# A change to a kernel

A Trainium2 kernel in raw Bass. Each change is traced through the code before it is run; then its result is given, and at the end why.

## The inputs

From the reference program:

~~~python
D_MODEL = 1024
BATCH = 1
SEQ = 512
DEPTH = 1
HEAD_DIM = 64
MOBA_HEADS = 8
MOBA_WIDTH = MOBA_HEADS * HEAD_DIM
MOBA_BLOCK = 256
MOBA_TOPK = 3
MOBA_Q_BLOCK = 64
ALIBI_MAX = 8.0
GLA_HEADS = 4
GLA_DK = 64
GLA_DV = 128
GLA_KEY_WIDTH = GLA_HEADS * GLA_DK
GLA_VAL_WIDTH = GLA_HEADS * GLA_DV
GLA_GATE_RANK = 16
GLA_GATE_TAU = 16.0
GLA_CHUNK = 64
MIX_WIDTH = MOBA_WIDTH + GLA_VAL_WIDTH
PROJ_WIDTH = 3 * MOBA_WIDTH + 2 * GLA_KEY_WIDTH + 2 * GLA_VAL_WIDTH + GLA_GATE_RANK
N_EXPERTS = 32
TOP_K = 4
D_EXPERT = D_MODEL
SWIGLU_ALPHA = 1.702
SWIGLU_LIMIT = 7.0
MOE_ROW_BLOCK = 128
PLE_DIM = 256
EPS = 1e-6
kernel_name = 'hybrid_moba_gla_moe_ple'
_drawn_inputs = setup_inputs
def setup_inputs(seed: int = 0) -> dict:
    key = jax.random.key(seed)
    ks = jax.random.split(key, 19)
    L = DEPTH
    def nrm(k, shape, scale):
        return jax.random.normal(k, shape, jnp.float32) * scale
    return {
        'x': nrm(ks[0], (BATCH, SEQ, D_MODEL), 1.0),
        'p': nrm(ks[1], (DEPTH, BATCH, SEQ, PLE_DIM), 1.0),
        'g_mix': 1.0 + nrm(ks[2], (L, D_MODEL), 0.01),
        'w_in': nrm(ks[3], (L, D_MODEL, PROJ_WIDTH), D_MODEL ** -0.5),
        'w_gla_gate': nrm(ks[4], (L, GLA_GATE_RANK, GLA_KEY_WIDTH), GLA_GATE_RANK ** -0.5),
        'b_gla_gate': nrm(ks[5], (L, GLA_KEY_WIDTH), 0.1),
        'g_gla_norm': 1.0 + nrm(ks[6], (L, GLA_DV), 0.01),
        'w_out': nrm(ks[7], (L, MIX_WIDTH, D_MODEL), MIX_WIDTH ** -0.5),
        'g_ffn': 1.0 + nrm(ks[8], (L, D_MODEL), 0.01),
        'w_router': nrm(ks[9], (L, D_MODEL, N_EXPERTS), D_MODEL ** -0.5),
        'b_router': nrm(ks[10], (L, N_EXPERTS), 0.01),
        'w1': nrm(ks[11], (L, N_EXPERTS, D_MODEL, 2 * D_EXPERT), D_MODEL ** -0.5),
        'b1': nrm(ks[12], (L, N_EXPERTS, 2 * D_EXPERT), 0.01),
        'w2': nrm(ks[13], (L, N_EXPERTS, D_EXPERT, D_MODEL), D_EXPERT ** -0.5),
        'b2': nrm(ks[14], (L, N_EXPERTS, D_MODEL), 0.01),
        'w_ple_gate': nrm(ks[15], (L, D_MODEL, D_MODEL), D_MODEL ** -0.5),
        'w_ple_proj': nrm(ks[16], (L, PLE_DIM, D_MODEL), PLE_DIM ** -0.5),
        'g_ple': 1.0 + nrm(ks[17], (L, D_MODEL), 0.01),
        'g_final': 1.0 + nrm(ks[18], (D_MODEL,), 0.01),
    }
def setup_inputs(seed=0):
    import zlib
    import numpy as np
    out = dict(_drawn_inputs(seed))
    spreads = {}
    factors = {'g_gla_norm': 12.562,
     'b1': 25.215,
     'b2': 96.544,
     'g_ple': 200.0,
     'g_final': 199.029,
     'g_mix': 2.981,
     'g_ffn': 11.529,
     'b_router': 13.264}
    for name, (base, spread) in spreads.items():
        noise = np.random.default_rng([zlib.crc32(name.encode()), seed]).standard_normal(out[name].shape)
        drawn = base * np.exp(spread * noise) if base else spread * noise
        out[name] = __import__('jax').numpy.asarray(drawn.astype(out[name].dtype))
    for name, factor in factors.items():
        out[name] = (out[name] * factor).astype(out[name].dtype)
    return out
~~~

## The kernel

This version passes the check below. Parts that the changes do not touch are left out, as marked.

~~~python
from contextlib import ExitStack
import concourse.bass as bass
from concourse import mybir
F32 = mybir.dt.float32
I32 = mybir.dt.int32
U32 = mybir.dt.uint32
U8 = mybir.dt.uint8
F32R = mybir.dt.float32r
ALU = mybir.AluOpType
ACT = mybir.ActivationFunctionType
AX = mybir.AxisListType
P = 128
SEQ = 512
D = 1024
NT = SEQ // P
NC = D // P
# ... lines 17 to 20 left out
RANK = 16
TAU = 16.0
NE = 32
# ... lines 24 to 30 stand in the diff
MAXFULL = (SEQ - 1) // CAP
LIMIT = 7.0
# ... lines 33 to 35 left out
NK = 12
STRIP = 32
# ... lines 38 to 47 stand in the diff
    with ctx:
        def sb(name, shape, dt=F32):
# ... lines 50 to 52 left out
        f_rows = nc.dram_tensor("f_rows", (SEQ, D), F32, kind="Internal").ap()
        def scope(*shapes):
            with ExitStack() as held_here:
                return [held_here.enter_context(nc.sbuf_tensor(name, shape, dt)) for name, shape, dt in shapes]
# ... lines 57 to 63 stand in the diff
            for s in shape:
                n *= s
            v = W[:, at:at + n]
# ... lines 67 to 69 left out
        xs = in_w(4096, NT, D)
# ... lines 71 to 82 left out
        gffn = W[:, 22528:23552]
        H = sb("H", [P, NT, D])
# ... lines 85 to 91 left out
        before = sb("before", [P, P])
# ... lines 93 to 130 left out
        slot_gate = sb("slot_gate", [P, 2 * NBLK])
# ... lines 132 to 144 left out
        _, wagh, wagl, _, PWl = scope(("skip1", [P, 3712], F32), ("wagh", [P, NC, RANK], F32R), ("wagl", [P, NC, RANK], F32R),
# ... lines 146 to 163 left out
        key, rnk, pos, off = (M[:, a:a + NE] for a in (3584, 3616, 3648, 3680))
        cmp3 = M[:, 2560:2560 + NE * NE].rearrange("p (b e) -> p b e", b=NE)
        oh_tok = M[:, 4640:5152].rearrange("p (a e) -> p a e", e=NE)
        BB, HID, selS, OH, _, BBS, HIDT, tok_rows, _, T1, T2, XG, XT, SIG, _, sel = scope(
# ... lines 168 to 171 left out
            ("XG", [CAP, D], F32), ("XT", [P, NC, CAP], F32), ("SIG", [P, NQ, 256], F32),
            ("skip6", [P, 8192], F32), ("sel", [P, P], F32R))
        def w_slot(k):
            return W[:, k * 2048:(k + 1) * 2048]
        TL, = scope(("TL", [P, 9728], F32))
# ... lines 177 to 183 stand in the diff
        slot_tok, GT = gst[0:CAP, :], gst[CAP:P, :]
        ps = ctx.enter_context(nc.psum_tensor("ps", [P, 8, 512], F32))
# ... lines 186 to 195 left out
        w_in_s = [sem(f"w_slot_in{k}") for k in range(NK)]
# ... lines 197 to 268 left out
        pp_out = sem("pp_out")
        ple_scaled = sem("ple_scaled")
# ... lines 271 to 278 left out
        w1_used = sem("w1_used")
        w2_used = sem("w2_used")
# ... lines 281 to 291 left out
        comb_added = sem("comb_added")
        count_ready = sem("count_ready")
        gate_hi_out = sem("gate_hi_out")
# ... lines 295 to 298 left out
        slot_gates_out = sem("slot_gates_out")
# ... lines 300 to 306 left out
        y_tile_out = sem("y_tile_out")
        gple_in = sem("gple_in")
        gfin_in = sem("gfin_in")
        gate_split = sem("gate_split")
# ... lines 311 to 324 left out
        GRP_GATE = 9
        GRP = {"qk_g": 11, "v_g": 15, "q": 19, "k": 23, "ktok": 27, "r": 29, "v": 33}
# ... lines 327 to 333 stand in the diff
        dbase = [0, 128, 384, 768]
# ... lines 335 to 352 stand in the diff
                load_chunk(sp, k, e)
        def load_w2(sp, b, e):
            for j in range(4):
                sp.wait_ge(w2_used, (b - 1) * 4 + (j + 1))
                load_chunk(sp, NC + j, e)
        def load_gate(sp, g):
            sp.dma_start(w_slot(g).rearrange("p (c n) -> p c n", c=2),
                         w_ple_gate[0, 256 * g:256 * (g + 1), :].rearrange("(c p) n -> p c n", p=P)).then_inc(w_in_s[g], 16)
        def tail_parts(t):
            return [(0, D)] if t < NT - 1 else [(0, 512), (512, D)]
        def extra_count(eng):
            return eng.value_load(tab[0:1, NBLK:NBLK + 1], min_val=0, max_val=NEXTRA)
        block = ctx.enter_context(nc.Block())
        @block.sync
        def _(sp):
# ... lines 368 to 412 left out
            load_chunk(sp, 11, 0)
# ... lines 414 to 418 left out
            with sp.Fori(0, n + (NE - 2)) as i:
                b = i + 2
                before_e = sp.value_load(tab[0:1, bass.ds(b - 1, 1)], min_val=0, max_val=NE - 1)
                e = sp.value_load(tab[0:1, bass.ds(b, 1)], min_val=0, max_val=NE - 1)
# ... lines 423 to 432 stand in the diff
                sp.wait_ge(o_ready, t + 1)
                sp.dma_start(out[0, t * P:(t + 1) * P, :], OUTB[:, t % 2]).then_inc(o_stored[t % 2], 16)
# ... lines 435 to 437 left out
        def _(pool):
            made = [0]
            def link(ins):
                made[0] += 1
                ins.then_inc(pool_step, 1)
                pool.wait_ge(pool_step, made[0])
# ... lines 444 to 497 left out
            def gather(b):
# ... lines 499 to 501 left out
                pool.indirect_dma_start(XG[0:rows], None, f_rows,
                                        bass.IndirectOffsetOnAxis(ap=row_of[0:rows, b:b + 1].bitcast(U32), axis=0),
# ... lines 504 to 508 left out
            def ple_rstd(t):
                pool.wait_ge(pp_ss, t + 1)
                link(pool.tensor_scalar(ss[:, 5:6], ss[:, 7:8], 1.0 / D, EPS, ALU.mult, ALU.add))
                pool.tensor_tensor(rstd[:, 5:6], ss[:, 5:6], mhalf[:, 0:1], ALU.pow).then_inc(pp_rs, 1)
                pool.wait_ge(pp_rs, t + 1)
            pool.memset(selS[:].bitcast(F32), 0.0).then_inc(pair_ready, 1)
            gather(1)
            ple_rstd(0)
            pool.wait_ge(slot_gates, 1)
            pool.iota(tok_rows[:], [[1, SEQ]], base=-SEQ, channel_multiplier=0, allow_small_or_imprecise_dtypes=True).then_inc(tok_row_ready, 1)
            def scale_ple(i):
                t, w = i // GPARTS, D // GPARTS
# ... lines 521 to 527 stand in the diff
                    pool.wait_ge(tab_ready, 1)
# ... lines 529 to 540 stand in the diff
        @block.scalar
        def _(act):
# ... lines 543 to 550 left out
            act.activation(wagh[:], wag[:], ACT.Copy).then_inc(wag_hi, 1)
            act.wait_ge(turned_out, 1)
            for g in range(NC):
                act.wait_ge(proj, g + 1)
                act.activation(aTh[:, g], ps[:, g], ACT.Copy, scale=vc[:, g:g + 1]).then_inc(proj_out, 1)
            def upper(i):
                act.wait_ge(wst_in[0], 16 * (i + 1))
                for k in range(4):
                    if i == 0:
                        act.wait_ge(xs_ready, NT)
                    elif k < 3:
# ... lines 562 to 564 left out
                    act.activation(PWh[:, 2 * k:2 * k + 2], wst[:, 0, 2 * k:2 * k + 2], ACT.Copy).then_inc(p_hi, 1)
                    if i == 0 and k == 2:
                        evac(GRP_AG, agT)
            def evac(g, dst, scale=1.0):
                act.wait_ge(proj, g + 1)
                act.activation(dst, ps[0:dst.shape[0], g % 4], ACT.Copy, scale=scale).then_inc(proj_out, 1)
# ... lines 571 to 602 left out
            for hp in range(2):
                act.wait_ge(proj, GRP["ktok"] + hp + 1)
                act.activation(ktok[:, :, hp * P:(hp + 1) * P], ps[:, (GRP["ktok"] + hp) % 4].rearrange("p (t f) -> p t f", t=NT),
                               ACT.Copy).then_inc(proj_out, 1)
            for t in range(NT):
# ... lines 608 to 615 left out
                act.activation(rg[:, t], ps[:, g % 4], ACT.Copy).then_inc(sig_r, 1)
# ... lines 617 to 621 left out
            def late_values(t):
                act.wait_ge(proj, GRP["v"] + t + 1)
                act.activation(v_[:, t], ps[:, LATE_BANK[t]], ACT.Copy).then_inc(proj_out, 1)
# ... lines 625 to 629 left out
            def pt_copy(u):
# ... lines 631 to 634 left out
                act.activation(PTs[:, u % 2, 0:n], ps[:, 6 + u % 2, 0:n], ACT.Copy).then_inc(pt_out, 1)
# ... lines 636 to 643 left out
            for t in range(NT):
# ... lines 645 to 664 left out
                act.activation(actT[:, 0:4, t * P:(t + 1) * P], ps[:, 0].rearrange("p (c q) -> p c q", c=4), ACT.Copy).then_inc(tm_out, 1)
# ... lines 666 to 670 left out
            act.activation(BB[:], b1raw, ACT.Copy).then_inc(bb_hi, 1)
# ... lines 672 to 677 left out
            def ple_square(t):
                act.wait_ge(pp_done, t + 1)
                act.activation(pleo[:, t], ple_rows(t), ACT.Square, accum_out=ss[:, 7:8]).then_inc(pp_ss, 1)
            def ple_scale(t):
                act.wait_ge(pp_rs, t + 1)
                act.activation(pleo[:, t], ple_rows(t), ACT.Copy, scale=rstd[:, 5:6]).then_inc(pp_out, 1)
            def choose_bias(b, small, first=False, second=False):
# ... lines 685 to 692 left out
                act.activation(dst[0:2 * NE, 0:rows], pair[0:2 * NE, bass.ds(b, 1)].to_broadcast([2 * NE, rows]), ACT.Copy).then_inc(sel_ready, 1)
                act.activation(dst[2 * NE:P, rows:P], pair[2 * NE:P, bass.ds(b, 1)].to_broadcast([2 * NE, P - rows]), ACT.Copy).then_inc(sel_ready, 1)
# ... lines 695 to 698 left out
            def hidden_out(b, small):
                if small:
                    act.wait_ge(th_done, b * 2 + 2)
                    four = ps[:, 7].rearrange("p (f q) -> p f q", f=4)
                    act.activation(HIDT[:, 0:4, 0:SMALL], four[:, :, 0:SMALL], ACT.Copy).then_inc(hid_out6, 1)
                    act.activation(HIDT[:, 4:8, 0:SMALL], four[:, :, SMALL:P], ACT.Copy).then_inc(hid_out7, 1)
# ... lines 705 to 708 left out
                act.activation(HIDT[:, 6:8, 2 * STRIP:CAP], six[:, :, CAP:P], ACT.Copy).then_inc(hid_out6, 1)
                act.wait_ge(th_done, b * 2 + 2)
                act.activation(HIDT[:, 0:4, :], ps[:, 7].rearrange("p (f q) -> p f q", f=4)[:, :, 0:CAP], ACT.Copy)
                act.activation(HIDT[:, 6:8, 0:2 * STRIP].rearrange("p s (g t) -> p g s t", g=2),
                               ps[:, 7].rearrange("p (g s q) -> p g s q", g=2, s=2)[:, :, :, CAP:P], ACT.Copy).then_inc(hid_out7, 1)
            def store_y(b, small, first=False):
# ... lines 715 to 717 left out
                act.activation(gcol[0:rows], slot_gate[0:rows, bass.ds(b, 1)], ACT.Copy).then_inc(gcol_ready, 1)
                act.wait_ge(gcol_ready, b + 1)
                act.wait_ge(w2_used, b * 4 + 4)
                if not first:
                    act.wait_ge(comb_done, b * 4)
                if small:
                    act.activation(YH[:, 0:512], ps[:, 3], ACT.Copy, scale=gcol[:]).then_inc(y_hi, 1)
# ... lines 725 to 727 left out
            def expert_block(b, last, this, next, ple=None, second=False):
                choose_bias(b + 1, next, second=second)
                if second:
                    act.wait_ge(bb_ready, 2)
                    act.wait_ge(gd_ready, 1)
                    act.activation(BBS[0:2 * NE], BB[0:2 * NE, 0:2].bitcast(F32), ACT.Copy)
                    act.activation(BBS[2 * NE:P, 0], BB[0:2 * NE, 2].bitcast(F32), ACT.Copy)
                    act.activation(BBS[2 * NE:P, 1], BB[2 * NE:P, 0].bitcast(F32), ACT.Copy).then_inc(bb_ready, 1)
                if ple is not None:
                    ple_square(ple)
                    ple_scale(ple)
                sigmoid(b, this)
                hidden_out(b, this)
                store_y(b - 1, last, second)
            choose_bias(0, False, True)
            for i, (bank, c0, c1) in enumerate(((5, 0, 5), (6, 5, NC))):
                act.wait_ge(xt_done, i + 1)
                act.activation(XT[:, c0:c1], ps[:, bank, 0:(c1 - c0) * CAP].rearrange("p (c j) -> p c j", j=CAP), ACT.Copy).then_inc(xt_out, 1)
# ... lines 746 to 748 left out
            ple_square(0)
            ple_scale(0)
# ... lines 751 to 783 stand in the diff
                    if t >= 2 and i == 0:
                        act.wait_ge(o_stored[t % 2], 16 * (t // 2))
                    act.activation(OUTB[:, t % 2, lo:hi], H[:, t, lo:hi], ACT.Square, accum_out=sst[:, t + i:t + i + 1]).then_inc(h3_ss, 1)
            def h2_turned(t):
                for i in range(2):
                    act.wait_ge(h2t_done, 2 * t + i + 1)
                    if t >= 2:
# ... lines 791 to 797 stand in the diff
                a = 4 - 2 * (t % 2)
# ... lines 799 to 807 left out
        def _(pe):
# ... lines 809 to 835 left out
            for i, (name, _) in enumerate(CH):
                if name == "r":
# ... lines 838 to 845 left out
                    for c in range(7):
                        t, r = c // 2, GC * (c % 2)
                        bank, at = 4 + c % 2 + 2 * (t // 2), 256 * (t % 2)
# ... lines 849 to 882 left out
            def mix_out(t, n, c):
                last_tile = t == NT - 1
                first_c, last_c = (4, 3) if last_tile and n == 0 else (0, NC - 1)
                bank = 5 - n if last_tile else 3
# ... lines 887 to 1034 left out
            def ple_tile(t, parts=(0, 1)):
                if t >= 2:
                    pe.wait_ge(pp_out, t)
                for n in parts:
                    for c in range(2):
                        last = pe.matmul(ps[:, PLE_BANKS[t][n]], pT[:, c, t * P:(t + 1) * P], wpp[:, c, n * 512:(n + 1) * 512],
                                         start=(c == 0), stop=(c == 1))
                if parts[-1] == 1:
                    last.then_inc(pp_done, 1)
# ... lines 1044 to 1048 left out
            def turn_gates():
                pe.wait_ge(gd_ready, 1)
                pe.wait_ge(pp_out, 1)
# ... lines 1052 to 1054 left out
            def turn_x(b, wait_six):
                pe.wait_ge(xg_in, b * 16 + 16)
                for c in range(NC):
                    bank, at = X_PLACE[c]
# ... lines 1059 to 1063 left out
            def add_b1(b, small, first=False, third=False):
# ... lines 1065 to 1071 left out
                for r in range(2 if small else NQ):
                    if small:
# ... lines 1074 to 1077 left out
            def w1_chunk(b, k, small):
                pe.wait_ge(w_in_s[k], b * 16 + 16)
                if k == 0:
                    pe.wait_ge(xt_out, b * 2 + 2)
                for r in range(2 if small else NQ):
                    for q in range(4):
                        g, n = strip_small(r, q) if small else strip(r, q)
                        last = pe.matmul(ps[STRIP * q:STRIP * (q + 1), r], XT[:, k, STRIP * g:STRIP * (g + 1)],
# ... lines 1086 to 1092 stand in the diff
                    if first:
                        pe.wait_ge(gt_out, 1)
                        pe.wait_ge(pp_out, 1)
                    elif final:
                        pe.wait_ge(y_hi, b)
# ... lines 1098 to 1110 stand in the diff
                        bank, at = Y_PLACE[r]
# ... lines 1112 to 1118 stand in the diff
                flat = HID[:].rearrange("p r n -> p (r n)")
                pe.wait_ge(hid_ready, b + 1)
                if small:
# ... lines 1122 to 1127 left out
                pe.wait_ge(xt_out, 4 if first else b * 2 + 2)
                for i, f in enumerate((4, 5, 0, 1, 2, 3)):
# ... lines 1130 to 1147 stand in the diff
                        rows, cols = (slice(h * SMALL, (h + 1) * SMALL), slice(0, 512)) if small else (slice(0, CAP), slice(h * 512, (h + 1) * 512))
                        last = pe.matmul(ps[:, bank + h], OH[rows, to], y[rows, cols], start=(m == 0), stop=(m == 1))
                last.then_inc(comb_done, 1)
            def expert_block(b, last, this, ple=None, older=None):
# ... lines 1152 to 1161 stand in the diff
                if ple is not None:
                    pe.wait_ge(pp_out, ple + 1)
                turn_hidden(b, this)
                turn_x(b + 1, not this)
            pe.wait_ge(pt2_out, 2)
            pe.wait_ge(lg_out, NT)
            ple_tile(0, (0,))
# ... lines 1169 to 1174 left out
            ple_tile(0, (1,))
# ... lines 1176 to 1183 left out
                    turn_gates()
            for j in range(4):
# ... lines 1186 to 1202 stand in the diff
                if j == 0:
                    pe.wait_ge(lin_clip, n + NE)
                elif j == 1:
                    pe.wait_ge(xt_out, (n + NE) * 2 + 2)
# ... lines 1207 to 1212 stand in the diff
                        pe.wait_ge(last_out, 3)
                        pe.wait_ge(comb_added, (n + (NE - 1)) * 4)
                    last = pe.matmul(ps[:, Y_BANK[t] + i], gst[:, t * P:(t + 1) * P], rows_b2[:, i * 512:(i + 1) * 512], start=True, stop=True)
                last.then_inc(y_tile, 1)
            pe.wait_ge(slot_tok_ready, 1)
            for t in range(2):
                last_rows_tile(t)
            def turn_h2(t):
                pe.wait_ge(y_tile_out, t + 1)
                for i in range(2):
                    if t >= 1:
                        pe.wait_ge(h2l_out, 2 * t - 1 + i)
                    for c in range(4):
# ... lines 1226 to 1256 stand in the diff
        def _(dve):
            made = [0]
            def link(ins):
                made[0] += 1
                ins.then_inc(dve_step, 1)
                dve.wait_ge(dve_step, made[0])
            def mean(i, src):
                return dve.tensor_scalar(ss[:, i:i + 1], src, 1.0 / D, EPS, ALU.mult, ALU.add)
# ... lines 1265 to 1288 left out
            dve.memset(pair[:, NBLK:NTAB], 0.0).then_inc(pair_ready, 1)
# ... lines 1290 to 1322 left out
            for c in range(7):
                bank, at = 4 + c % 2 + 2 * (c // 4), 256 * ((c // 2) % 2)
                if c >= 1:
                    dve.wait_ge(st_ready, 2 * c)
                for hp in range(2):
                    dve.scalar_tensor_tensor(out=st[:, c + 1, hp], in0=st[:, c, hp], scalar=eG[:, hp, c * GC + GC - 1:c * GC + GC],
                                             in1=ps[:, bank, at + hp * P:at + (hp + 1) * P], op0=ALU.mult, op1=ALU.add).then_inc(st_ready, 1)
# ... lines 1330 to 1335 left out
            def add_mix(t, n, bank=3):
# ... lines 1337 to 1339 left out
                dve.tensor_tensor(H[:, t, n * 512:(n + 1) * 512], H[:, t, n * 512:(n + 1) * 512], ps[:, bank], ALU.add).then_inc(h_ready, 1)
# ... lines 1341 to 1406 left out
            def clamp(b, small, first=False):
                nq = 2 if small else NQ
                dve.wait_ge(w1_used, b * NC + NC)
# ... lines 1410 to 1424 left out
            def x_out(b, small):
                rows = SMALL if small else CAP
                for i, (bank, c0, c1) in enumerate(((5, 0, 5), (6, 5, NC))):
                    dve.wait_ge(xt_done, b * 2 + (i + 1))
                    dve.tensor_copy(XT[:, c0:c1, 0:rows],
                                    ps[:, bank, 0:(c1 - c0) * CAP].rearrange("p (c j) -> p c j", j=CAP)[:, :, 0:rows]).then_inc(xt_out, 1)
            def y_strips(out_sem):
                for r in range(NQ):
                    bank, at = Y_PLACE[r]
                    ins = dve.tensor_copy(YR[STRIP * r:STRIP * (r + 1), 768:D], ps[CAP:P, bank, at:at + 256])
                    if out_sem is y_moved or r == NQ - 1:
                        ins.then_inc(out_sem, 1)
            def split_y(b, small, first=False):
# ... lines 1438 to 1444 stand in the diff
                dve.tensor_copy(gcol2[0:rows], slot_gate[0:rows].rearrange("p (h b) -> p h b", h=2)[:, :, bass.ds(b, 1)]).then_inc(y_moved, 1)
                dve.wait_ge(y_moved, b * 6 + 1)
                dve.tensor_scalar(OH[0:rows], tok_rows[0:rows], gcol2[0:rows, 1:2], None, ALU.is_equal).then_inc(y_moved, 5 if small else 1)
                dve.wait_ge(w2_used, b * 4 + 4)
                if small:
# ... lines 1450 to 1455 left out
                dve.tensor_scalar(YH[0:CAP, 768:D], YR[:, 768:D], gcol2[0:CAP, 0:1], None, ALU.mult).then_inc(y_moved, 1)
                dve.wait_ge(y_moved, b * 6 + 6)
                dve.scalar_tensor_tensor(out=YL[0:CAP, 768:D], in0=YR[:, 768:D], scalar=gcol2[0:CAP, 0:1], in1=YH[0:CAP, 768:D].bitcast(F32),
                                         op0=ALU.mult, op1=ALU.subtract)
                dve.wait_ge(y_hi, b + 1)
# ... lines 1461 to 1473 stand in the diff
                split_y(b - 1, last, second)
# ... lines 1475 to 1477 left out
            def experts_of(t0, t1):
                a = slice(t0 * TOPK, t1 * TOPK)
# ... lines 1480 to 1483 left out
            def token_rows(t0, t1):
                for t in range(t0, t1):
                    a = slice(t * TOPK, (t + 1) * TOPK)
                    ins = dve.tensor_scalar(oh_tok[:, a], oh[:, a], tok[:, t:t + 1], None, ALU.mult)
                link(ins)
            def ranks(t0, t1, src):
                for t in range(t0, t1):
                    a = slice(t * TOPK, (t + 1) * TOPK)
                    ins = dve.tensor_tensor(prod[:, a], oh[:, a], src[:, t:t + 1].to_broadcast([P, TOPK, NE]), ALU.mult)
                link(ins)
                a = slice(t0 * TOPK, t1 * TOPK)
# ... lines 1495 to 1529 left out
            def rows_from(sums, dst):
                link(dve.tensor_scalar(none[:, 0:dst.shape[1]], sums, 0.0, tok[0:CAP, NT:NT + 1], ALU.is_equal, ALU.mult))
                return dve.scalar_tensor_tensor(out=dst, in0=sums, scalar=float(SEQ), in1=none[:, 0:dst.shape[1]], op0=ALU.add, op1=ALU.add)
# ... lines 1533 to 1538 left out
            for i in range(2):
                rows = slice((2 * i + 1) * NE, (2 * i + 2) * NE)
# ... lines 1541 to 1547 left out
            link(dve.scalar_tensor_tensor(out=key, in0=cnt[:], scalar=float(NE), in1=it_b[:, 0:NE], op0=ALU.mult, op1=ALU.add))
            link(dve.tensor_scalar(key[:, 0:2], it_b[:, 0:2], -100.0, None, ALU.add))
# ... lines 1550 to 1558 stand in the diff
            link(dve.tensor_scalar(off, off, float(CAP - SMALL), None, ALU.mult))
            link(dve.tensor_tensor(key, cnt[:], off, ALU.add))
# ... lines 1561 to 1565 left out
            link(dve.tensor_tensor(xbase[:], xbase[:], pos, ALU.subtract))
            link(dve.tensor_scalar(xbase[:], xbase[:], float(NE - 1), None, ALU.add))
            link(dve.tensor_tensor(xcmp, it_b[:, 0:NEXTRA].unsqueeze(2).to_broadcast([P, NEXTRA, NE]),
                                   xend[:].unsqueeze(1).to_broadcast([P, NEXTRA, NE]), ALU.is_ge))
            link(dve.tensor_reduce(tabf[:, NE:NBLK], xcmp, AX.X, ALU.add))
            link(dve.tensor_tensor(cmp3, it_b[:, 0:NE].unsqueeze(2).to_broadcast([P, NE, NE]), pos.unsqueeze(1).to_broadcast([P, NE, NE]),
# ... lines 1572 to 1574 left out
            link(dve.tensor_scalar(tabf[:, NE:NBLK], tabf[:, NE:NBLK], float(NE - 1), None, ALU.min))
            link(dve.tensor_scalar(tabf[:, NBLK:NBLK + 1], xend[:, NE - 1:NE], 0.0, None, ALU.add))
            dve.tensor_copy(tab[:], tabf[0:1, :]).then_inc(count_ready, 1)
            dve.tensor_scalar(pair[:, 2:NBLK], tabf[:, 2:NBLK], own[:, 0:1], None, ALU.is_equal).then_inc(pair_ready, 1)
            link(dve.tensor_tensor(Jm, Jm, off.unsqueeze(1).to_broadcast([P, NT, NE]), ALU.add))
# ... lines 1580 to 1587 left out
            link(dve.tensor_tensor(Jm, Jm, off.unsqueeze(1).to_broadcast([P, NT, NE]), ALU.subtract))
# ... lines 1589 to 1599 left out
            link(dve.tensor_tensor(tables[:, :, 0:NBLK], it_b[:, 0:NBLK].unsqueeze(1).to_broadcast([P, A, NBLK]),
                                   Bs[:].unsqueeze(2).to_broadcast([P, A, NBLK]), ALU.is_equal))
            for t in range(NT):
                a = slice(t * TOPK, (t + 1) * TOPK)
                pr = dve.tensor_scalar(tables[:, a, NBLK:2 * NBLK], tables[:, a, 0:NBLK], tok[:, t:t + 1], None, ALU.mult)
            link(pr)
            link(dve.tensor_tensor(tables[:, :, 0:NBLK], tables[:, :, 0:NBLK], gates.to_broadcast([P, A, NBLK]), ALU.mult))
            dve.tensor_tensor(ohJ, it_j[:].unsqueeze(1).to_broadcast([P, A, CAP]), Js[:].unsqueeze(2).to_broadcast([P, A, CAP]),
                              ALU.is_equal).then_inc(gate_oh, 1)
# ... lines 1609 to 1615 stand in the diff
            n = extra_count(dve)
            dve.tensor_copy(last_slot[:, 0:1], slot_gate[0:CAP, bass.ds(n + (NBLK + NE - 1), 1)]).then_inc(last_ready, 1)
            dve.tensor_copy(last_slot[:, 1:2], slot_gate[0:CAP, bass.ds(n + (NE - 1), 1)]).then_inc(last_ready, 1)
            dve.wait_ge(tok_row_ready, 1)
            dve.wait_ge(last_ready, 2)
            dve.tensor_scalar(slot_tok, tok_rows[0:CAP], last_slot[:, 0:1], last_slot[:, 1:2], ALU.is_equal, ALU.mult).then_inc(slot_tok_ready, 1)
# ... lines 1622 to 1633 stand in the diff
            def add_last(t):
                dve.wait_ge(y_tile, t + 1)
                ins = dve.tensor_tensor(H[:, t], H[:, t], ps[:, Y_BANK[t]:Y_BANK[t] + 2].rearrange("p a n -> p (a n)"), ALU.add)
                ins.then_inc(y_tile_out, 1)
            def rest_h2(t):
                for i in range(2):
                    dve.wait_ge(h2h_out, 2 * t + i + 1)
                    dve.tensor_tensor(h2Tl[:, t % 2, 4 * i:4 * i + 4], ps[:, 6 + i].rearrange("p (c q) -> p c q", c=4),
                                      h2Th[:, t % 2, 4 * i:4 * i + 4].bitcast(F32), ALU.subtract).then_inc(h2l_out, 1)
# ... lines 1643 to 1650 stand in the diff
                dve.wait_ge(h3_ss, t + 1)
                if t < NT - 1:
                    mean(6, sst[:, t:t + 1]).then_inc(h3_ms, 1)
                else:
                    link(mean(7, sst[:, t:t + 1]))
                    dve.wait_ge(h3_ss, t + 2)
                    dve.scalar_tensor_tensor(out=ss[:, 6:7], in0=sst[:, t + 1:t + 2], scalar=1.0 / D, in1=ss[:, 7:8],
# ... lines 1658 to 1661 left out
                dve.scalar_tensor_tensor(out=OUTB[:, t % 2], in0=H[:, t], scalar=rstd[:, 6:7], in1=gfin, op0=ALU.mult,
# ... lines 1663 to 1679 stand in the diff
            for t in range(NT):
# ... lines 1681 to 1684 left out
_INS = ['x', 'p', 'g_mix', 'w_in', 'w_gla_gate', 'b_gla_gate', 'g_gla_norm', 'w_out', 'g_ffn', 'w_router', 'b_router',
        'w1', 'b1', 'w2', 'b2', 'w_ple_gate', 'w_ple_proj', 'g_ple', 'g_final']
# ... lines 1687 to 1704 left out
~~~

## The check

Each version is built for the chip and then run in the instruction-level simulator with its race detector on. The run must end, and the outputs must be finite and agree with the reference within bounds. A version can fail by a data race, a semaphore race, a deadlock, NaN or inf, wrong values, a read of memory that it has not written, or a refusal by the build. The simulator fills memory that was never written with NaN and refuses most reads of bytes that still belong to an earlier tile.

## Change 1, to the kernel above

~~~diff
--- before.py
+++ after.py
@@ -24,7 +24,8 @@
 TOPK = 4
 CAP = 96
 SMALL = 64
-NSMALL = 14
+NSMALL = 15
+LAST_SMALL = 28
 NEXTRA = 23
 NBLK = NE + NEXTRA
 NTAB = NBLK + 1
@@ -38,10 +39,10 @@
 NQ = CAP // STRIP
 PLE = 256
 GPARTS = 4
-COMB_AT = (1, 3, 4, 6)
-PLE_BLOCK = {2: 1, 3: 2, 4: 3}
+COMB_AT = {2: (0, 1), 5: (2, 3)}
+PLE_BLOCK = {2: 1, 3: 2}
 def is_small(b):
-    return 2 <= b <= 2 * NSMALL and b % 2 == 0
+    return b == 3 or (2 <= b <= LAST_SMALL and b % 2 == 0)
 def hybrid_layer(nc, x, p, g_mix, w_in, w_gla_gate, b_gla_gate, g_gla_norm, w_out, g_ffn, w_router, b_router,
                  w1, b1, w2, b2, w_ple_gate, w_ple_proj, g_ple, g_final, out):
     ctx = ExitStack()
@@ -57,7 +58,7 @@
         aTl, _, PWh, aTh = scope(("aTl", [P, NC, SEQ], F32R), ("skip0", [P, 24576 - NC * SEQ], F32),
                                  ("PWh", [P, NC, 512], F32R), ("aTh", [P, NC, SEQ], F32R))
         _, YH, YL = scope(("skip9", [P, 29696], F32), ("YH", [P, D], F32R), ("YL", [P, D], F32R))
-        GLO, GHI = scope(("GLO", [P, 4, 2048], F32R), ("GHI", [P, 4, 2048], F32R))
+        GLO, _, GHI = scope(("GLO", [P, 4, 2048], F32R), ("skip3", [P, 8192], F32), ("GHI", [P, 4, 2048], F32R))
         W = sb("W", [P, 24576])
         def in_w(at, *shape):
             n = 1
@@ -177,7 +178,7 @@
         _, h2Th, h2Tl = scope(("skip8", [P, 4096], F32), ("h2Th", [P, 2, NC, P], F32R), ("h2Tl", [P, 2, NC, P], F32R))
         SG = TL[:, 0:2048].rearrange("p (b n) -> p b n", b=2)
         OUTB = TL[:, 2048:4096].rearrange("p (b n) -> p b n", b=2)
-        gfin = W[:, 16384:16384 + D]
+        gfin = W[:, 8192:8192 + D]
         actf = actT[:].rearrange("p c n -> p (c n)")
         gple = actf[:, 0:D]
         rows_b2 = actf[:, 3 * D:4 * D]
@@ -327,7 +328,8 @@
         LATE_BANK = {2: 3, 3: 2}
         LATE_STEPS = [(2, 0, 8), (2, 8, 24), (3, 0, 12), (3, 12, 24)]
         NGRP = 37
-        Y_BANK = [6, 0, 2, 0]
+        Y_BANK = [6, 2, 0, 0]
+        COMB_BANK = [3, 5, 3, 5]
         LAST_COMB = [0, 5, 0, 5]
         TURN_BANK = [2, 1]
         slope = [2.0 ** (-8.0 * (h + 1) / MH) for h in range(MH)]
@@ -335,18 +337,18 @@
         X_PLACE = [(5, c * CAP) if c < 5 else (6, (c - 5) * CAP) for c in range(NC)]
         HID_PLACE = {4: (6, 0), 5: (6, P), 0: (7, 0), 1: (7, P), 2: (7, 2 * P), 3: (7, 3 * P)}
         Y_PLACE = [(3, 0), (3, 256), (4, 0)]
-        PLE_BANKS = [(3, 4), (5, 6), (5, 6), (5, 6)]
+        PLE_BANKS = [(3, 4), (5, 6), (5, 6), (0, 1)]
         def strip(r, q):
             return (q, r) if q < NQ else (r, NQ)
         def strip_small(r, q):
             return q % 2, r + 2 * (q // 2)
-        def load_chunk(sp, k, e):
+        def load_chunk(sp, k, e, at=None):
             if k < NC:
                 sp.dma_start(w_slot(k), w1[0, bass.ds(e, 1), P * k:P * (k + 1), :].rearrange("o p n -> p (o n)")).then_inc(w_in_s[k], 16)
             else:
                 f = 256 * (k - NC)
-                sp.dma_start(w_slot(k).rearrange("p (c n) -> p c n", c=2),
-                             w2[0, bass.ds(e, 1), f:f + 256, :].rearrange("o (p c) n -> p (o c) n", c=2)).then_inc(w_in_s[k], 16)
+                sp.dma_start(w_slot(k if at is None else at).rearrange("p (c n) -> p c n", c=2),
+                             w2[0, bass.ds(e, 1), f:f + 256, :].rearrange("o (p c) n -> p (o c) n", c=2)).then_inc(w_in_s[k if at is None else at], 16)
         def load_w1(sp, b, e):
             for k in range(NC):
                 sp.wait_ge(w1_used, (b - 1) * NC + (k + 1))
@@ -423,10 +425,12 @@
                 load_w1(sp, b, e)
                 load_w2(sp, b - 1, before_e)
             last_e = sp.value_load(tab[0:1, bass.ds(n + (NE - 1), 1)], min_val=0, max_val=NE - 1)
-            load_w2(sp, n + (NE - 1), last_e)
             for g in range(4):
                 sp.wait_ge(w1_used, (n + (NE - 1)) * NC + (g + 1))
                 load_gate(sp, g)
+            for j in range(4):
+                sp.wait_ge(w1_used, (n + (NE - 1)) * NC + (4 + j + 1))
+                load_chunk(sp, NC + j, last_e, 4 + j)
             sp.wait_ge(w2_used, (n + (NE - 1)) * 4 + 1)
             sp.dma_start(gfin, g_final.partition_broadcast(P)).then_inc(gfin_in, 16)
             for t in range(NT):
@@ -521,7 +525,8 @@
                 n = slice((i % GPARTS) * w, (i % GPARTS + 1) * w)
                 if i == 0:
                     pool.wait_ge(gple_in, 16)
-                    pool.wait_ge(pp_out, NT)
+                if i % GPARTS == 0:
+                    pool.wait_ge(pp_out, t + 1)
                 pool.tensor_tensor(pleo[:, t, n], pleo[:, t, n], gple[:, n], ALU.mult).then_inc(ple_scaled, 1)
             for b in range(NE - 1):
                 if b == 0:
@@ -529,12 +534,15 @@
                 gather(b + 2)
                 if b + 1 in PLE_BLOCK:
                     ple_rstd(PLE_BLOCK[b + 1])
-                if 5 <= b < 5 + GPARTS * NT:
+                if 5 <= b < 5 + GPARTS * (NT - 1):
                     scale_ple(b - 5)
             n = extra_count(pool)
             for i in range(NEXTRA):
                 with pool.If(n > i):
                     gather(NE + 1 + i)
+            ple_rstd(NT - 1)
+            for i in range(GPARTS * (NT - 1), GPARTS * NT):
+                scale_ple(i)
             for t in range(NT):
                 pool.wait_ge(h3_ms, t + 1)
                 pool.tensor_tensor(rstd[:, 6:7], ss[:, 6:7], mhalf[:, 0:1], ALU.pow).then_inc(h3_rs, 1)
@@ -751,33 +759,33 @@
             act.wait_ge(slot_gates, 1)
             act.activation(slot_gate[0:CAP], ps[0:CAP, 7, 0:2 * NBLK], ACT.Copy).then_inc(slot_gates_out, 1)
             act.wait_ge(slot_gates_out, 1)
-            act.activation(slot_gate[SMALL:P].rearrange("p (h b) -> p h b", h=2)[:, :, 2:2 * NSMALL + 1:2],
-                           ps[0:SMALL, 7, 0:2 * NBLK].rearrange("p (h b) -> p h b", h=2)[:, :, 2:2 * NSMALL + 1:2],
-                           ACT.Copy).then_inc(slot_gates_out, 1)
+            for c in (slice(2, LAST_SMALL + 1, 2), slice(3, 4)):
+                act.activation(slot_gate[SMALL:P].rearrange("p (h b) -> p h b", h=2)[:, :, c],
+                               ps[0:SMALL, 7, 0:2 * NBLK].rearrange("p (h b) -> p h b", h=2)[:, :, c],
+                               ACT.Copy).then_inc(slot_gates_out, 1)
             hidden_out(0, False)
             act.wait_ge(gt_done, 1)
             act.activation(GT, ps[CAP:P, 3], ACT.Copy).then_inc(gt_out, 1)
-            act.wait_ge(slot_gates_out, 2)
+            act.wait_ge(slot_gates_out, 3)
             expert_block(1, False, False, True, second=True)
             for b in range(2, 5):
-                expert_block(b, is_small(b - 1), is_small(b), is_small(b + 1), PLE_BLOCK[b])
-            with act.Fori(0, NSMALL - 2) as i:
+                expert_block(b, is_small(b - 1), is_small(b), is_small(b + 1), PLE_BLOCK.get(b))
+            with act.Fori(0, LAST_SMALL // 2 - 2) as i:
                 expert_block(i * 2 + 5, True, False, True)
                 expert_block(i * 2 + 6, False, True, False)
-            expert_block(2 * NSMALL + 1, True, False, False)
+            expert_block(LAST_SMALL + 1, True, False, False)
             act.wait_ge(count_ready, 1)
             n = extra_count(act)
-            with act.Fori(0, n + (NE - 2 * NSMALL - 2)) as i:
-                expert_block(i + (2 * NSMALL + 2), False, False, False)
+            with act.Fori(0, n + (NE - LAST_SMALL - 2)) as i:
+                expert_block(i + (LAST_SMALL + 2), False, False, False)
             act.wait_ge(w1_used, (n + NE) * NC)
+            act.wait_ge(w2_used, (n + (NE - 1)) * 4)
+            for g in range(4):
+                act.wait_ge(w_in_s[g], (n + NE) * 16 + 16)
+                act.activation(GHI[:, g], w_slot(g), ACT.Copy).then_inc(gate_hi_out, 1)
             act.wait_ge(w2_used, (n + NE) * 4)
             act.activation(YR[:, 0:512], ps[0:CAP, 3], ACT.Copy).then_inc(last_out, 1)
             act.activation(YR[:, 512:768], ps[0:CAP, 4, 0:256], ACT.Copy).then_inc(last_out, 1)
-            def gate_hi(g):
-                act.wait_ge(w_in_s[g], (n + NE) * 16 + 16)
-                act.activation(GHI[:, g], w_slot(g), ACT.Copy).then_inc(gate_hi_out, 1)
-            for g in range(3):
-                gate_hi(g)
             def tail_norm(t):
                 for i, (lo, hi) in enumerate(tail_parts(t)):
                     act.wait_ge(h3_ready, t + i + 1)
@@ -791,7 +799,8 @@
                         act.wait_ge(gm_done, 2 * (t - 1))
                     act.activation(h2Th[:, t % 2, 4 * i:4 * i + 4], ps[:, 6 + i].rearrange("p (c q) -> p c q", c=4), ACT.Copy).then_inc(h2h_out, 1)
             h2_turned(0)
-            gate_hi(3)
+            ple_square(NT - 1)
+            ple_scale(NT - 1)
             for t in range(NT):
                 if t < NT - 1:
                     h2_turned(t + 1)
@@ -1086,7 +1095,10 @@
                                          w_slot(k)[:, n * 512:(n + 1) * 512], start=False, stop=(k == NC - 1))
                 last.then_inc(w1_used, 1)
             def w2_chunk(b, j, small, first=False, final=False):
-                pe.wait_ge(w_in_s[NC + j], b * 16 + 16)
+                if final:
+                    pe.wait_ge(w_in_s[4 + j], b * 16 + 32)
+                else:
+                    pe.wait_ge(w_in_s[NC + j], b * 16 + 16)
                 if j == 0:
                     pe.wait_ge(hid_out6, b + 1)
                     pe.wait_ge(hid_out7, b + 1)
@@ -1098,13 +1110,14 @@
                         pe.wait_ge(y_lo, b)
                     else:
                         pe.wait_ge(comb_added, b * 4)
+                w2j = w_slot(4 + j if final else NC + j)
                 for ff in range(2):
                     f = 2 * j + ff
                     if small:
                         for q in range(4):
                             g, half = q % 2, q // 2
                             last = pe.matmul(ps[STRIP * q:STRIP * (q + 1), 3], HIDT[:, f, STRIP * g:STRIP * (g + 1)],
-                                             w_slot(NC + j)[:, ff * 1024 + half * 512:ff * 1024 + (half + 1) * 512],
+                                             w2j[:, ff * 1024 + half * 512:ff * 1024 + (half + 1) * 512],
                                              start=(f == 0), stop=(f == NC - 1))
                         continue
                     for r in range(NQ):
@@ -1112,7 +1125,7 @@
                         for q in range(4):
                             g, n = strip(r, q)
                             last = pe.matmul(ps[STRIP * q:STRIP * (q + 1), bank, at:at + 256], HIDT[:, f, STRIP * g:STRIP * (g + 1)],
-                                             w_slot(NC + j)[:, ff * 1024 + n * 256:ff * 1024 + (n + 1) * 256],
+                                             w2j[:, ff * 1024 + n * 256:ff * 1024 + (n + 1) * 256],
                                              start=(f == 0 and at == 0), stop=(f == NC - 1 and r > 0))
                 last.then_inc(w2_used, 1)
             def turn_hidden(b, small, first=False):
@@ -1130,18 +1143,18 @@
                     bank, at = HID_PLACE[f]
                     if i == 2:
                         if first:
-                            pe.wait_ge(slot_gates_out, 2)
+                            pe.wait_ge(slot_gates_out, 3)
                         else:
                             pe.wait_ge(hid_out7, b)
                     last = pe.transpose(ps[:, bank, at:at + P], flat[:, f * P:(f + 1) * P], ident[:])
                     if i in (1, 5):
                         last.then_inc(th_done, 1)
-            def combine(b, small, t, bank=3):
+            def combine(b, small, t, bank):
                 if t == 0:
                     pe.wait_ge(y_hi, b + 1)
                     pe.wait_ge(y_lo, b + 1)
-                elif bank == 3:
-                    pe.wait_ge(comb_added, b * 4 + t)
+                elif t >= 2 and bank == COMB_BANK[t]:
+                    pe.wait_ge(comb_added, b * 4 + (t - 1))
                 to = slice(t * P, (t + 1) * P)
                 for m, y in enumerate((YH, YL)):
                     for h in range(2):
@@ -1152,10 +1165,13 @@
                 add_b1(b, this, third=(ple == 1))
                 for k in range(NC):
                     w1_chunk(b, k, this)
-                    if k in COMB_AT:
-                        combine(b - 2, this if older is None else older, COMB_AT.index(k))
+                    for t in COMB_AT.get(k, ()):
+                        if ple is not None and t == 3:
+                            pe.wait_ge(pp_out, ple + 1)
+                        combine(b - 2, this if older is None else older, t, COMB_BANK[t])
                     if ple is not None and k == 3:
                         pe.wait_ge(hid_out6, b)
+                        pe.wait_ge(comb_added, (b - 2) * 4 + 2)
                         ple_tile(ple)
                 for j in range(4):
                     w2_chunk(b - 1, j, last)
@@ -1186,17 +1202,17 @@
                 w2_chunk(0, j, False, True)
             turn_hidden(1, False)
             turn_x(2, True)
-            for b in range(2, 5):
-                expert_block(b, is_small(b - 1), is_small(b), PLE_BLOCK[b], is_small(b - 2))
-            with pe.Fori(0, NSMALL - 2) as i:
-                expert_block(i * 2 + 5, True, False)
-                expert_block(i * 2 + 6, False, True)
-            expert_block(2 * NSMALL + 1, True, False)
-            expert_block(2 * NSMALL + 2, False, False, older=True)
+            for b in range(2, 7):
+                expert_block(b, is_small(b - 1), is_small(b), PLE_BLOCK.get(b), is_small(b - 2))
+            with pe.Fori(0, LAST_SMALL // 2 - 3) as i:
+                expert_block(i * 2 + 7, True, False)
+                expert_block(i * 2 + 8, False, True)
+            expert_block(LAST_SMALL + 1, True, False)
+            expert_block(LAST_SMALL + 2, False, False, older=True)
             pe.wait_ge(count_ready, 1)
             n = extra_count(pe)
-            with pe.Fori(0, n + (NE - 2 * NSMALL - 3)) as i:
-                expert_block(i + (2 * NSMALL + 3), False, False)
+            with pe.Fori(0, n + (NE - LAST_SMALL - 3)) as i:
+                expert_block(i + (LAST_SMALL + 3), False, False)
             pe.wait_ge(b2_in, 16)
             for j in range(4):
                 w2_chunk(n + (NE - 1), j, False, final=True)
@@ -1207,6 +1223,8 @@
                 else:
                     pe.wait_ge(comb_added, (n + (NE - 2)) * 4 + (j - 1))
                 combine(n + (NE - 2), False, j, LAST_COMB[j])
+            pe.wait_ge(comb_added, (n + (NE - 2)) * 4 + 3)
+            ple_tile(NT - 1, (0,))
             def last_rows_tile(t):
                 for i in range(2):
                     if t == 0:
@@ -1226,31 +1244,27 @@
                         last = pe.transpose(ps[:, 6 + i, c * P:(c + 1) * P], H[:, t, (4 * i + c) * P:(4 * i + c + 1) * P], ident[:])
                     last.then_inc(h2t_done, 1)
             turn_h2(0)
-            last_rows_tile(2)
+            ple_tile(NT - 1, (1,))
             for t in range(NT):
                 if t == 1:
-                    pe.wait_ge(y_tile_out, 2)
+                    pe.wait_ge(y_tile_out, 3)
                     last_rows_tile(3)
-                    pe.wait_ge(y_tile_out, 3)
                 pe.wait_ge(h2l_out, 2 * t + 2)
                 if t >= 2:
                     pe.wait_ge(gm_sig, t - 1)
                 for i in range(2):
-                    if t == 0 and i == 0:
-                        terms = [(c, ht, GHI) for c in range(NC) for ht in (h2Th, h2Tl)] + [(c, h2Th, GLO) for c in range(NC)]
-                    else:
-                        terms = [(c, ht, gw) for c in range(NC) for ht, gw in ((h2Th, GHI), (h2Th, GLO), (h2Tl, GHI))]
+                    terms = [(c, ht, gw) for c in range(NC) for ht, gw in ((h2Th, GHI), (h2Th, GLO), (h2Tl, GHI))]
                     for m, (c, ht, gw) in enumerate(terms):
                         g = c // 2
-                        if t == 0 and i == 0 and c % 2 == 0:
-                            if gw is GLO:
-                                pe.wait_ge(gate_split, g + 1)
-                            elif ht is h2Th:
-                                pe.wait_ge(gate_hi_out, g + 1)
+                        if t == 0 and i == 0 and m % 6 == 0:
+                            pe.wait_ge(gate_split, g + 1)
                         at = (c % 2) * D + i * 512
                         last = pe.matmul(ps[:, 4 - 2 * (t % 2) + i], ht[:, t % 2, c], gw[:, g, at:at + 512],
                                          start=(m == 0), stop=(m == 3 * NC - 1))
                     last.then_inc(gm_done, 1)
+                    if t == 0 and i == 0:
+                        pe.wait_ge(pp_out, NT)
+                        last_rows_tile(2)
                     if i == 0 and t < NT - 1:
                         turn_h2(t + 1)
         @block.vector
@@ -1438,7 +1452,7 @@
                 rows = P if small else CAP
                 if first:
                     dve.wait_ge(gt_done, 1)
-                    dve.wait_ge(slot_gates_out, 2)
+                    dve.wait_ge(slot_gates_out, 3)
                 else:
                     dve.wait_ge(y_lo, b)
                     dve.wait_ge(comb_done, b * 4)
@@ -1461,13 +1475,13 @@
                 dve.scalar_tensor_tensor(out=YL[0:CAP, 0:768], in0=ps[0:CAP, 3:5].rearrange("p a n -> p (a n)")[:, 0:768],
                                          scalar=gcol2[0:CAP, 0:1], in1=YH[0:CAP, 0:768].bitcast(F32),
                                          op0=ALU.mult, op1=ALU.subtract).then_inc(y_lo, 1)
-            def add_combined(b, t, bank=3):
+            def add_combined(b, t, bank):
                 dve.wait_ge(comb_done, b * 4 + (t + 1))
                 dve.tensor_tensor(H[:, t], H[:, t], ps[:, bank:bank + 2].rearrange("p a n -> p (a n)"), ALU.add).then_inc(comb_added, 1)
             def expert_block(b, last, this, next, second=False):
                 if not second:
                     for t in range(NT):
-                        add_combined(b - 2, t)
+                        add_combined(b - 2, t, COMB_BANK[t])
                 clamp(b, this)
                 swiglu(b, this)
                 x_out(b + 1, next)
@@ -1550,9 +1564,9 @@
             link(dve.tensor_tensor(cmp3, key.unsqueeze(2).to_broadcast([P, NE, NE]), key.unsqueeze(1).to_broadcast([P, NE, NE]), ALU.is_gt))
             link(dve.tensor_reduce(rnk, cmp3, AX.X, ALU.add))
             link(dve.tensor_scalar(off, rnk, float(NSMALL + 2) - 0.5, None, ALU.is_ge))
-            link(dve.tensor_scalar(pos, rnk, 2.0, -2.0, ALU.mult, ALU.add))
+            link(dve.tensor_scalar(pos, rnk, 2.0, -4.0, ALU.mult, ALU.add))
             link(dve.tensor_tensor(pos, pos, rnk, ALU.max))
-            link(dve.scalar_tensor_tensor(out=pos, in0=off, scalar=-float(2 * NSMALL - 1), in1=pos, op0=ALU.mult, op1=ALU.add))
+            link(dve.scalar_tensor_tensor(out=pos, in0=off, scalar=-25.0, in1=pos, op0=ALU.mult, op1=ALU.add))
             link(dve.tensor_scalar(key, rnk, float(NE - 1) - 0.5, -3.0, ALU.is_ge, ALU.mult))
             link(dve.tensor_tensor(pos, pos, key, ALU.add))
             link(dve.scalar_tensor_tensor(out=off, in0=rnk, scalar=1.5, in1=off, op0=ALU.is_ge, op1=ALU.subtract))
@@ -1609,7 +1623,7 @@
             swiglu(0, False, True)
             link(dve.tensor_tensor(prod, oh, gates.to_broadcast([P, A, NE]), ALU.mult))
             dve.tensor_reduce(Gd, prod.rearrange("p (t k) e -> p t e k", k=TOPK), AX.X, ALU.add).then_inc(gd_ready, 1)
-            dve.wait_ge(slot_gates_out, 2)
+            dve.wait_ge(slot_gates_out, 3)
             rows_from(slot_gate[0:CAP, NBLK + 2:2 * NBLK], row_of[:, 2:NBLK]).then_inc(tab_ready, 1)
             dve.wait_ge(tab_ready, 1)
             dve.wait_ge(count_ready, 1)
@@ -1622,12 +1636,12 @@
             expert_block(1, False, False, True, True)
             for b in range(2, 5):
                 expert_block(b, is_small(b - 1), is_small(b), is_small(b + 1))
-            with dve.Fori(0, NSMALL - 2) as i:
+            with dve.Fori(0, LAST_SMALL // 2 - 2) as i:
                 expert_block(i * 2 + 5, True, False, True)
                 expert_block(i * 2 + 6, False, True, False)
-            expert_block(2 * NSMALL + 1, True, False, False)
-            with dve.Fori(0, n + (NE - 2 * NSMALL - 2)) as i:
-                expert_block(i + (2 * NSMALL + 2), False, False, False)
+            expert_block(LAST_SMALL + 1, True, False, False)
+            with dve.Fori(0, n + (NE - LAST_SMALL - 2)) as i:
+                expert_block(i + (LAST_SMALL + 2), False, False, False)
             def gate_lo(g):
                 dve.wait_ge(gate_hi_out, g + 1)
                 dve.tensor_tensor(GLO[:, g], w_slot(g), GHI[:, g].bitcast(F32), ALU.subtract).then_inc(gate_split, 1)
@@ -1643,8 +1657,7 @@
             def tail(t):
                 for i, (lo, hi) in enumerate(tail_parts(t)):
                     dve.wait_ge(gm_sig, t + i + 1)
-                    if t == 0:
-                        dve.wait_ge(ple_scaled, GPARTS * NT)
+                    dve.wait_ge(ple_scaled, GPARTS * (t + 1))
                     link(dve.tensor_tensor(SG[:, t % 2, lo:hi], SG[:, t % 2, lo:hi], pleo[:, t, lo:hi], ALU.mult))
                     dve.tensor_tensor(H[:, t, lo:hi], H[:, t, lo:hi], SG[:, t % 2, lo:hi], ALU.add).then_inc(h3_ready, 1)
             def last_norm(t):
@@ -1663,17 +1676,14 @@
                                          op1=ALU.mult).then_inc(o_ready, 1)
             for t in range(NT):
                 add_combined(n + (NE - 2), t, LAST_COMB[t])
+                gate_lo(t)
             dve.wait_ge(w2_used, (n + NE) * 4)
             dve.wait_ge(y_lo, n + (NE - 1))
             y_strips(last_out)
-            gate_lo(0)
             dve.wait_ge(comb_added, (n + (NE - 1)) * 4)
             add_last(0)
-            gate_lo(1)
+            add_last(1)
             rest_h2(0)
-            gate_lo(2)
-            gate_lo(3)
-            add_last(1)
             rest_h2(1)
             for t in range(2, NT):
                 add_last(t)
~~~

### Trace

1. Hunks in diff order.
- Constants: `NSMALL` 15, new `LAST_SMALL` 28; `is_small` becomes b=3 plus even 2..28. `COMB_AT` becomes a dict and `PLE_BLOCK` loses tile 3.
- `GHI` moves from words 8192 to 16384 of its scope. `gfin` moves to `W[8192:9216]`.
- `Y_BANK` [6,2,0,0], new `COMB_BANK` [3,5,3,5], PLE tile 3 in banks (0,1).
- SP: the last w2 goes to slots 4..7, after the gates.
- Pool: `scale_ple` waits per tile; tile 3 is handled after the gathers.
- ACT: a third `slot_gates_out` increment, new loop bounds, all four gate copies before the `YR` copies, PLE tile 3 after `h2_turned(0)`.
- PE: w2 slot for `final`, `combine` banks and waits, loops, tail order.
- DVE: banks, rank-to-position formula, loops, `gate_lo` placement, tail waits.

2. Does the position formula match `is_small`? Experts 0 and 1 have key about -100, so ranks 0 and 1. `pos = max(2r-4, r)`: ranks 0,1,2,3,4,5,16 give 0,1,2,3,4,6,28. `off` is rank >= 16.5. Rank 17 gives 30-25=5, rank 28 gives 27, rank 29 gives 29, rank 30 gives 31, rank 31 gives 33-3=30. This is a permutation of 0..31, and ranks 2..16 (15 of them) land on exactly 2,3,4,6,...,28. The later `off` is 1 for ranks 2..16 only. Closed.

3. Can `NEXTRA` = 23 be too few? In the abstract, 15 experts with 97 rows and 9 small ones with 65 use 2040 of 2048 assignments and need 24 extras. That needs a very particular routing; the drawn router averages 64 per expert with random weights, which is not that pattern. A weakness for adversarial data, hardly for these inputs.

4. Loop ranges. ACT and DVE: python blocks 1..4, `Fori(0,12)` gives 5..28, then 29, then 30..n+31. Flags at b=3: last True, this True, next True; at b=4: True, True, False; at 5: True, False, True. PE: python 2..6, `Fori(0,11)` gives 7..28, then 29, 30, then 31..n+31. `older` at b=5 is `is_small(3)` = True although `this` is False, which is why 5 and 6 were peeled; b=7 uses False for block 5. Block 30 passes `older=True` for 28. All agree.

5. Slot gates. Copies for columns 2..28 step 2 and for 3 write rows 64..127 after `wait_ge(slot_gates_out, 1)`; they are disjoint. Printed consumers now wait 3, including the bank 7 reuse in `turn_hidden(first)`. Gathers take a python `b` up to 32 and above, so small row counts can follow `is_small`. Closed.

6. Consecutive small blocks 2,3,4 share `selS`. Is `choose_bias(3)` ordered after `add_b1(2)` reads it? The deciding lines are left out; large blocks already reuse `sel` back to back in the old dynamic loop, but the wait itself is not visible. Open, not evidence of a fault.

7. Combining into banks 5,6. In block b, tile 1 at k=2: x of b in banks 5,6 was read because `w1_chunk(b,0)` waited `xt_out` b*2+2. Hidden rows of b-1 in bank 6, if large, are the subject of `turn_x(b, wait_six)`, whose body is left out. If b-1 is small, `hidden_out` reads bank 7 only. Tile 2 in bank 3 waits `comb_added` +1, tile 3 in bank 5 waits +2. Before `turn_hidden(b)` and `turn_x(b+1)`, `w2_chunk(b-1,0)` waits `comb_added` (b-1)*4, all four adds of b-2. Bank use is ordered.

8. PLE tiles 1 and 2 at k=3 use 5,6: the new wait (b-2)*4+2 covers tile 1's add. Tile 3's combine at k=5 waits `pp_out` ple+1. Is there a cycle? ACT reaches `ple_square` after `choose_bias`, and Pool reaches `ple_rstd(1)` after `gather(3)`, which concerns `XG` emptied by `turn_x(2)`. No visible wait needs k>=5. The wait inside `choose_bias` is again left out; reading `sel` ends at `add_b1`, before k=0.

9. Last w2. Let b = n+31. SP waits `w1_used` b*8+4+j+1, which is the read of slot 4+j by the last w1. Slot semaphore: n+32 w1 loads give 16(b+1); the extra one gives b*16+32, the value PE waits for. The earlier load had completed before that `w1_used`, so increments do not mix. The gates wait b*8+g+1 and reach (b+1)*16+16, as ACT expects.
`GHI` lies on slots 8..11; ACT waits `w2_used` (n+31)*4, block n+30's last read. No later load goes there. `GLO` lies on slots 0..3, in place. `gfin` sits in slot 4 and is loaded after final chunk 0, its last reader. Closed.

10. Does the final w2 in banks 3,4 wait for combines of block n+29? It waits `y_lo` b, and DVE does those adds before `split_y(n+30)`. Yes. Final combines: tile 1 in bank 5 after `xt_out`; tile 2 in bank 0 after +1; tile 3 in bank 5 after +2.

11. PLE tile 3. Bank 0 is written after `comb_added` +3, so the add from banks 0,1 is over; bank 1 likewise. ACT squares after `pp_done` 4, Pool computes `pp_rs` 4 after its gathers, ACT scales to `pp_out` 4. PE waits `pp_out` NT before `last_rows_tile(2)` in 0,1. `ss[:, 7:8]` is reused by DVE only in the last norm, after `ple_scaled` 16. `pT` and `wpp` must survive to the tail; their placement and any SP wait on `pp_out` are left out.

12. Tail banks: rows tile 0 in 6,7; tile 1 in 2,3 after `last_out` 3; gates t=0 in 4,5; gates t=1 in 2,3 after `y_tile_out` 3, so tile 1 was added. Tile 3 in 0,1 after `y_tile_out` 3. `turn_h2(0)` waits `y_tile_out` 1.

13. Deadlock in the tail? DVE: adds with `gate_lo(t)`, needing ACT's copies, which need only earlier `w1_used`/`w2_used` and SP loads. Then strips, `add_last(0)`, `add_last(1)`, `rest_h2(0)`. PE issues rows 0, 1, turn 0, PLE, gates, then waits `pp_out`, supplied by ACT and Pool without DVE. `rest_h2(1)` needs `turn_h2(1)`, which needs `y_tile_out` 2, already given; `add_last(2)` gets `y_tile` 3 and `add_last(3)` follows `y_tile_out` 3. No cycle.

14. Gate terms: three per c, so `m % 6 == 0` hits even c, and `gate_split` g+1 implies `GHI[g]` too. `ple_scaled` 4(t+1) matches Pool's order: 12 parts in b=5..16, then 4.

15. Weighing: every printed count and bank closes. What remains is unseen, among it the `choose_bias` wait with adjacent small blocks, the left-out lines of `turn_x`, and the lifetime of `pT` and `wpp`. The riskiest new access is the combine into banks 5,6, closed afterwards by `wait_ge(comb_added, b * 4)` in `w2_chunk`. The forecast is a pass.

Verdict before the run: it passes the check (chance of passing: 75 in 100).

### Result

The version passed the check. It also gave the right result on a Trainium2 chip.

## Why change 1 passed

A near version failed with a semaphore race:

~~~text
SemaphoreRace: PE (I-5335) waits for semaphore $122 w_slot_in8 >= 496, which can be met by SP (I-244) (incremented it to 496) and also by SP (I-313) (incremented it to 512): on hardware the wait may pass after either.
~~~

From that version to this one:

~~~diff
--- before.py
+++ after.py
@@ -349,5 +349,5 @@
                 f = 256 * (k - NC)
                 sp.dma_start(w_slot(k if at is None else at).rearrange("p (c n) -> p c n", c=2),
-                             w2[0, bass.ds(e, 1), f:f + 256, :].rearrange("o (p c) n -> p (o c) n", c=2)).then_inc(w_in_s[k], 16)
+                             w2[0, bass.ds(e, 1), f:f + 256, :].rearrange("o (p c) n -> p (o c) n", c=2)).then_inc(w_in_s[k if at is None else at], 16)
         def load_w1(sp, b, e):
             for k in range(NC):
@@ -1096,5 +1096,8 @@
                 last.then_inc(w1_used, 1)
             def w2_chunk(b, j, small, first=False, final=False):
-                pe.wait_ge(w_in_s[NC + j], b * 16 + 16)
+                if final:
+                    pe.wait_ge(w_in_s[4 + j], b * 16 + 32)
+                else:
+                    pe.wait_ge(w_in_s[NC + j], b * 16 + 16)
                 if j == 0:
                     pe.wait_ge(hid_out6, b + 1)
~~~

The easiest place to break was the last expert's second weights. They now load into slots 4 to 7 as soon as `sp.wait_ge(w1_used, (n + (NE - 1)) * NC + (4 + j + 1))` passes. PE runs `w2_chunk(b - 1, j, last)` only after all eight w1 chunks, so this load can be issued before PE has waited for the previous expert's w2.

The near version still incremented `w_in_s[k]`, with k from 8 to 11. At n = 0, `w2_chunk(30, 0)` waits for 30*16+16 = 496 on `w_slot_in8`. The message names SP increments to 496 and to 512. Nothing made the first load complete before the second was issued, so parts of both could fill the count. The rule comes from the message. The Trainium skill's page on DMA says the same: two DMAs in flight on one semaphore can satisfy a wait early, so each in-flight slot needs its own.

The passing version uses `then_inc(w_in_s[k if at is None else at], 16)`. Before the extra load, PE had waited for slot 4+j's final w1 load, consumed it and raised `w1_used`. The n+32 w1 loads give 16(n+32); the extra one gives 16(n+33). With b = n+31 that is exactly `b * 16 + 32`.

The trace in hindsight. The forecast was right. Step 9 decided it: it recounted b*16+32 and gave the reason that separates this version from the near one, that the earlier load had completed before `w1_used`. Step 15 ranked the combine into banks 5 and 6 as riskiest, while the near version broke at the semaphore of step 9.

Steps 6, 7 and 11 left doubts on unprinted lines (`choose_bias`, `turn_x`, the placement of `pT` and `wpp`); the pass settles them for the simulated run. Step 5 also rested in part on the left-out gather lines. Step 3's routing recounts to 15*97 + 9*65 = 2040 with 24 extra blocks against `NEXTRA = 23`; this input does not settle that case.

To carry over. When a load is moved to another buffer and issued earlier, check which semaphore it increments: for every wait on that semaphore that does not count the new load, the new load's increments must be ordered after that wait or after the increments that it counts. Then recount the consumer's threshold, including the extra load.
